# A change to a kernel

A Trainium2 kernel in raw Bass. Each change is traced through the code before it is run; then its result is given, and at the end why.

## The inputs

From the reference program:

~~~python
D_MODEL = 1024
BATCH = 1
SEQ = 1024
DEPTH = 2
DEC_BATCH = 8
DEC_SEQ = 4
PAST_LEN = 2048
PAGE_SIZE = 128
HEAD_DIM = 128
SB_HEADS = 12
BRANCH_WIDTH = 1536
MEM_HEADS = 4
MEM_WIDTH = 512
MIX_WIDTH = 2048
MEM_LEN = 256
POOL_WINDOWS = (2, 4, 8, 16)
POOL_GROUPS = 4
POOL_GROUP_WIDTH = 384
POOL_STATE_LEN = 15
POOL_IN_WIDTH = 4096
SB_IN_WIDTH = 7168
SB_BIAS_INIT = -7.0
Q_BLOCK = 128
RMS_EPS = 1e-6
N_POOL_LAYERS = (DEPTH + 1) // 2
N_SB_LAYERS = DEPTH // 2
kernel_name = "hybrid_pool_stickbreak_memory_decode_step"
_drawn_inputs = setup_inputs
def setup_inputs(seed: int = 0) -> dict:
    key = jax.random.key(seed)
    ks = jax.random.split(key, 21)
    f32 = jnp.float32
    n_pages = PAST_LEN // PAGE_SIZE
    n_used = DEC_BATCH * n_pages
    n_phys = n_used + n_used // 4
    def nrm(k, shape, scale=1.0):
        return jax.random.normal(k, shape, f32) * scale
    page_table = jax.random.permutation(ks[7], n_phys)[:n_used].reshape(DEC_BATCH, n_pages).astype(jnp.int32)
    return {
        "x_prompt": nrm(ks[0], (BATCH, SEQ, D_MODEL)),
        "x_sample": nrm(ks[1], (DEC_BATCH, DEC_SEQ, D_MODEL)),
        "cache_mem_k": nrm(ks[2], (DEPTH, DEC_BATCH, MEM_LEN, MEM_HEADS, HEAD_DIM)),
        "cache_mem_v": nrm(ks[3], (DEPTH, DEC_BATCH, MEM_LEN, MEM_HEADS, HEAD_DIM)),
        "state_pool": nrm(ks[4], (N_POOL_LAYERS, DEC_BATCH, POOL_STATE_LEN, BRANCH_WIDTH)),
        "cache_sb_k": nrm(ks[5], (N_SB_LAYERS, n_phys, PAGE_SIZE, SB_HEADS, HEAD_DIM)),
        "cache_sb_v": nrm(ks[6], (N_SB_LAYERS, n_phys, PAGE_SIZE, SB_HEADS, HEAD_DIM)),
        "page_table": page_table,
        "mem_prompt": nrm(ks[8], (BATCH, MEM_LEN, D_MODEL)),
        "norm_g": 1.0 + nrm(ks[9], (DEPTH, D_MODEL), 0.05),
        "w_in_pool": nrm(ks[10], (N_POOL_LAYERS, D_MODEL, POOL_IN_WIDTH), D_MODEL ** -0.5),
        "w_pool_grp": nrm(ks[11], (N_POOL_LAYERS, POOL_GROUPS, POOL_GROUP_WIDTH, POOL_GROUP_WIDTH), POOL_GROUP_WIDTH ** -0.5),
        "pool_scale": 1.0 + nrm(ks[12], (N_POOL_LAYERS, BRANCH_WIDTH), 0.05),
        "w_in_sb": nrm(ks[13], (N_SB_LAYERS, D_MODEL, SB_IN_WIDTH), D_MODEL ** -0.5),
        "sb_bias": SB_BIAS_INIT + nrm(ks[19], (N_SB_LAYERS, SB_HEADS), 0.3),
        "mem_norm_g": 1.0 + nrm(ks[14], (DEPTH, D_MODEL), 0.05),
        "w_mem_kv": nrm(ks[15], (DEPTH, D_MODEL, 2 * MEM_WIDTH), D_MODEL ** -0.5),
        "mem_q_g": 1.0 + nrm(ks[16], (DEPTH, HEAD_DIM), 0.05),
        "mem_k_g": 1.0 + nrm(ks[17], (DEPTH, HEAD_DIM), 0.05),
        "w_out": nrm(ks[18], (DEPTH, MIX_WIDTH, D_MODEL), MIX_WIDTH ** -0.5),
    }
def setup_inputs(seed=0):
    import zlib
    import numpy as np
    out = dict(_drawn_inputs(seed))
    spreads = {}
    factors = {'cache_sb_k': 3.065, 'pool_scale': 2.769, 'sb_bias': 8.0, 'mem_q_g': 8.0}
    for name, (base, spread) in spreads.items():
        noise = np.random.default_rng([zlib.crc32(name.encode()), seed]).standard_normal(out[name].shape)
        drawn = base * np.exp(spread * noise) if base else spread * noise
        out[name] = __import__('jax').numpy.asarray(drawn.astype(out[name].dtype))
    for name, factor in factors.items():
        out[name] = (out[name] * factor).astype(out[name].dtype)
    return out
~~~

## The kernel

This version passes the check below. Parts that the changes do not touch are left out, as marked.

~~~python
from contextlib import ExitStack
import concourse.bass as bass
from concourse import mybir
F32 = mybir.dt.float32
F32R = mybir.dt.float32r
I32 = mybir.dt.int32
ALU = mybir.AluOpType
ACT = mybir.ActivationFunctionType
AX_X = mybir.AxisListType.X
P = 128
D = 1024
KD = D // P
SEQ = 1024
NB_S, T_S = 8, 4
SAMPLES = NB_S * T_S
T = SEQ + SAMPLES
NT = 3
TT = T // NT
TILES = SEQ // P
LAST = T - P
HEADS, HD = 12, 128
BW = HEADS * HD
MH = 4
# ... lines 24 to 26 left out
GROUPS, GB = 4, 3
GW = GB * P
# ... lines 29 to 32 left out
EPS = 1e-6
# ... lines 34 to 37 left out
class Kit:
    def __init__(self, nc, ctx, tag, side=None):
        self.nc, self.ctx, self.tag, self.side, self.sems = nc, ctx, tag, side, []
        ctx.callback(self.release)
    def sb(self, name, shape, dt=F32):
        return self.ctx.enter_context(self.nc.sbuf_tensor(self.tag + name, shape, dt, side=self.side))
# ... lines 44 to 46 left out
    def sem(self, name):
        handle = self.nc.alloc_semaphore(name=self.tag + name)
        self.sems.append(handle)
        return handle
# ... lines 51 to 58 left out
HALF = T // 2
SUB = HALF // 2
K2 = KD // 2
RING, AHEAD = 8, 7
class Quads:
    TOKENS = {"P1": 0, "P2": 1, "P3": 2, "P4": 6, "P5": 5, "P6": 4, "P7": 3}
    def __init__(self, nc, k, c, i, src, columns):
        self.nc, self.k, self.i, self.src, self.columns, self.n = nc, k, i, src, columns, len(columns)
        self.full, self.lo = [], []
# ... lines 68 to 70 left out
        self.w_full, self.w_lo = self.two_kinds("w_lo", [P, RING, K2, P])
        self.wb = [c["w"][:, :, n * P:(n + 1) * P] for n in range(2)]
        self.wa = c["w"][:, :, 2 * P:3 * P]
        self.loaded_b = [k.sem(f"loaded_b{n}") for n in range(2)]
        self.loaded_a, self.combined, self.high, self.rest, self.done, self.copied, self.added = (
# ... lines 76 to 90 stand in the diff
                self.copy_at[p + 1, "P5"] = 2 * len(self.copy_at)
            if x in ("P2", "P3", "P7"):
                self.add_at[p, x] = 2 * len(self.add_at)
    def two_kinds(self, name, shape):
        full = self.k.sb(f"{name}_full", shape)
        return full, self.nc.alloc_sbuf_tensor_at(f"{self.k.tag}{name}", shape, F32R, offset=self.nc.sbuf_top)
    def allocate_tokens(self, n):
        full, lo = self.two_kinds(f"t_lo{n}", [P, K2, HALF])
        self.full.append(full)
        self.lo.append(lo)
    def raw(self, q, half):
        return self.full[{(0, 0): 0, (1, 0): 1, (1, 1): 2, (0, 1): 3}[q, half]]
    def allocate_rest(self):
        places = {n: self.k.sb(f"t_hi{n}", [P, K2, HALF], F32R) for n in (0, 1, 4, 2, 3, 5, 6)}
        self.hi = [places[n] for n in range(7)]
# ... lines 106 to 109 left out
    def load_b(self, sp, p):
        col = self.columns[p][1]
        if p >= 2:
            sp.wait_ge(self.rest, self.at[p - 2, "P4"] + 1)
        sp.dma_start(self.wb[p % 2], self.src[:, col:col + P].rearrange("(k p) n -> p k n", p=P)
                     ).then_inc(self.loaded_b[p % 2], 16)
    def load_a(self, sp, p):
        col = self.columns[p][0]
        if p:
            sp.wait_ge(self.rest, self.at[p - 1, "P3"] + 1)
        sp.dma_start(self.wa, self.src[:, col:col + P].rearrange("(k p) n -> p k n", p=P)).then_inc(self.loaded_a, 16)
# ... lines 121 to 127 left out
    def combine(self, gp, i):
        if i >= len(self.seq):
            return
        p, x = self.seq[i]
        a11, a12, a21, a22 = self.wa[:, 0:K2, :], self.wa[:, K2:KD, :], self.wb[p % 2][:, 0:K2, :], self.wb[p % 2][:, K2:KD, :]
        if x == "P5":
            if i >= RING:
# ... lines 135 to 141 stand in the diff
        if x == "P6":
            gp.wait_ge(self.combined, 4 * p + 2)
            gp.wait_ge(self.rest, self.at[p, "P1"] + 1)
            gp.tensor_tensor(a11, a22, a21, ALU.subtract).then_inc(self.combined, 1)
        if x == "P3":
            gp.wait_ge(self.combined, 4 * p + 3)
            gp.wait_ge(self.rest, self.at[p, "P2"] + 1)
            gp.tensor_tensor(a12, a12, a11, ALU.subtract).then_inc(self.combined, 1)
# ... lines 150 to 176 left out
    def token_first(self, dve, t):
        b11, b12, t1 = (self.full[n][:, :, self.token_columns(t)] for n in (0, 3, 5))
        dve.tensor_tensor(t1, b12, b11, ALU.subtract).then_inc(self.t_first, 1)
    def token_second(self, eng, t):
        b22, t1, t2 = (self.full[n][:, :, self.token_columns(t)] for n in (2, 5, 4))
        eng.wait_ge(self.t_first, t - 3)
        eng.tensor_tensor(t2, b22, t1, ALU.subtract).then_inc(self.t_second, 1)
    def token_others(self, gp, t):
        b21, b22, b12, t2, t4 = (self.full[n][:, :, self.token_columns(t)] for n in (1, 2, 3, 4, 6))
        gp.wait_ge(self.t_first, t - 3)
        gp.tensor_tensor(b12, b22, b12, ALU.subtract).then_inc(self.t_added, 1)
        gp.wait_ge(self.t_second, t - 3)
# ... lines 189 to 198 stand in the diff
            if t == 4:
                act.wait_ge(self.t_second, TILES - 3)
            if t in (0, 1, 2, 3, 6):
                act.wait_ge(self.t_added, 2 * (TILES - 3))
        act.activation(self.hi[t][:, :, cols], self.full[t][:, :, cols], ACT.Copy).then_inc(self.t_high, 1)
    def token_rest(self, dve, t, n, cols=slice(0, HALF)):
        dve.wait_ge(self.t_high, n)
        dve.tensor_tensor(self.lo[t][:, :, cols], self.full[t][:, :, cols], self.hi[t][:, :, cols].bitcast(F32), ALU.subtract
                          ).then_inc(self.t_rest, 1)
    def tokens_scalar(self, act, i):
# ... lines 209 to 221 stand in the diff
        pe.wait_ge(self.rest, i + 1)
# ... lines 223 to 229 stand in the diff
                pe.wait_ge(self.added, self.add_at[p - 1, "P2"] + n + 1)
            if x == "P2" and p:
                pe.wait_ge(self.copied, self.copy_at[p - 1, "P4"] + n + 1)
            if x in ("P6", "P3", "P7"):
                pe.wait_ge(self.copied, self.copy_at[p, {"P6": "P1", "P3": "P5", "P7": "P6"}[x]] + n + 1)
            if x == "P4":
                pe.wait_ge(self.added, self.add_at[p, "P7"] + n + 1)
            out, cols = self.bank(p, x)[n][:, 0:SUB], slice(n * SUB, (n + 1) * SUB)
# ... lines 238 to 248 left out
    def add(self, dve, p, x, target):
# ... lines 250 to 254 left out
def setup_phase(nc, c, A):
    with ExitStack() as ctx:
        k = Kit(nc, ctx, "s_")
        rows = k.sb("vector_rows", [P, P])
# ... lines 259 to 262 left out
        bank = k.ps("bank", 2)
        loaded, made, turned, kept, steps = (k.sem(n) for n in ("loaded", "made", "turned", "kept", "steps"))
        NV = 46
# ... lines 266 to 319 left out
    at = t * P
# ... lines 321 to 324 left out
def front_phase(nc, c, A, O, S, q, source):
    with ExitStack() as ctx:
        k = Kit(nc, ctx, "f_")
        NX, WC = 3, 2 * P
        x = k.sb("x", [P, NX, D])
        xn = k.sb("xn", [P, 2, D])
        grow = k.sb("grow", [P, D])
        ss = k.sb("ss", [P, 4, TILES + 1])
# ... lines 333 to 347 left out
        bank = k.ps("bank", 2)
        mb = k.ps("mb", 4)
        kb = k.ps("kb", 2)
        xl = [k.sem(f"xl{n}") for n in range(NX)]
# ... lines 352 to 355 left out
        N = TILES + 1
# ... lines 357 to 359 left out
        with nc.Block() as block:
# ... lines 361 to 412 left out
            def _(gp):
                def sums(t):
                    q.token_second(gp, t)
                    q.token_others(gp, t)
# ... lines 417 to 425 left out
            def _(act):
                def squares(t):
                    act.wait_ge(xl[t % NX], 32 * (t // NX + 1))
                    if t:
                        act.wait_ge(s["squared"], t)
                    else:
                        act.wait_ge(s["msq"], MJ)
                    act.activation(junk, x[:, t % NX, :], ACT.Square, accum_out=ss[:, 0, t:t + 1]).then_inc(s["squared"], 1)
                def root(g):
                    act.wait_ge(s["mean"], g + 1)
                    act.activation(ss[:, 2, tiles(g)], ss[:, 1, tiles(g)], ACT.Sqrt).then_inc(s["root"], 1)
                def evacuate(t):
                    act.wait_ge(s["turned"], 2 * t + 1)
                    for half, to, of, n in token_parts(t):
                        ins = act.activation(q.raw(0, half)[:, :, to:to + n], four(bank[0][:, :])[:, :, of:of + n], ACT.Copy)
                    ins.then_inc(s["hi"], 1)
# ... lines 442 to 549 left out
                    dve.wait_ge(s["squared"], tiles(g).stop)
# ... lines 551 to 554 left out
                    dve.reciprocal(ss[:, 3, tiles(g)], ss[:, 2, tiles(g)]).then_inc(s["inv"], 1)
# ... lines 556 to 563 left out
                def evacuate(t):
                    dve.wait_ge(s["turned"], 2 * t + 2)
                    for half, to, of, n in token_parts(t):
                        ins = dve.tensor_copy(q.raw(1, half)[:, :, to:to + n], four(bank[1][:, :])[:, :, of:of + n])
                    ins.then_inc(s["lo"], 1)
# ... lines 569 to 716 left out
                def turn(t):
                    pe.wait_ge(s["normed"], t + 1)
                    for half, free in enumerate((s["hi"], s["lo"])):
                        if t:
                            pe.wait_ge(free, t)
                        for kk in range(KD // 2):
                            at = half * KD // 2 + kk
                            ins = pe.transpose(bank[half][:, kk * P:(kk + 1) * P], xn[:, t % 2, at * P:(at + 1) * P],
                                               c["ident"][:, :])
                        ins.then_inc(s["turned"], 1)
# ... lines 727 to 756 left out
    def __init__(self, nc, k, c, A, S, i):
        self.nc, self.c, self.A, self.S, self.i = nc, c, A, S, i
        self.at = nc.sbuf_top - self.BELOW[i] - self.SIZE
        self.kl = [k.sem(f"kl{n}") for n in range(self.PAGES[i])]
        self.ql, self.rl, self.padded, self.ol, self.tail = (k.sem(n) for n in ("ql", "rl", "padded", "ol", "tail"))
# ... lines 762 to 789 left out
class QuerySquares:
    COLUMNS = TILES * MH + 1
    def __init__(self, k, c, sq, sqs, st):
        self.c, self.sq, self.sqs, self.st = c, sq, sqs, st
        self.squared, self.summed, self.scaled, self.rooted = (k.sem(n) for n in ("squared", "summed", "scaled", "rooted"))
        self.kept = k.sem("kept")
# ... lines 796 to 802 left out
    def sums(self, pe, h, bank):
        pe.wait_ge(self.squared, h + 1)
        for t in range(TILES):
            ins = pe.matmul(bank[:, t * MH + h:t * MH + h + 1], self.sq[h % 2][:, t * P:(t + 1) * P],
                            self.c["ones"][:, 0:1], start=True, stop=True)
        if h == MH - 1:
            ins = pe.matmul(bank[:, self.COLUMNS - 1:self.COLUMNS], self.sqs, self.c["ones"][:, 0:1], start=True, stop=True)
        ins.then_inc(self.summed, 1)
# ... lines 811 to 821 left out
    def store(self, sp, target):
        sp.wait_ge(self.scaled, 3)
        sp.dma_start(target, self.st[:, 0, :]).then_inc(self.kept, 16)
def pool_phase(nc, c, A, O, S, q, memory):
    with ExitStack() as ctx:
        k = Kit(nc, ctx, "p_")
        EXT = HIST + SEQ
        SX = HIST + T_S
        KEPT = HIST + SAMPLES
        order = (3, 2, 1, 0)
# ... lines 832 to 835 left out
        sums = [k.sb(f"sum{i}", [P, EXT]) for i in range(2)]
        ssum = [k.sb(f"ssum{i}", [P, NB_S, SX]) for i in range(2)]
        squares = QuerySquares(k, c, sums, ssum[0][:, :, :].rearrange("p b s -> p (b s)")[:, 0:P],
                               ssum[1][:, :, :].rearrange("p b s -> p (b s)")[:, 0:3 * QuerySquares.COLUMNS].rearrange(
                                   "p (a n) -> p a n", a=3))
# ... lines 841 to 843 left out
        tail = k.sb("tail", [KEPT, GW])
        q.allocate_banks(k)
        aux = k.ps("aux", 2)
# ... lines 847 to 1127 left out
        bank = k.ps("bank", 8)
# ... lines 1129 to 1134 left out
        sums = k.sb("sums", [P, 2, MH])
# ... lines 1136 to 1393 left out
class Arena:
    def __init__(self, nc, ctx, c, i):
        self.nc, self.k, self.c, self.i = nc, Kit(nc, ctx, f"ar{i}_", "right"), c, i
# ... lines 1397 to 1399 left out
        self.at = self.nc.sbuf_top
    def rounded(self, name, shape, at):
        return self.nc.alloc_sbuf_tensor_at(f"ar{self.i}_{name}", shape, F32R, offset=self.at + at)
class OutAhead:
    def __init__(self, nc, ctx, c, A, S, i, arena):
        self.k, self.c, self.A, self.S, self.i, self.arena = Kit(nc, ctx, f"of{i}_", "right"), c, A, S, i, arena
        self.order = list(range(KM)) if i == 0 else list(range(10)) + [12, 13, 14, 15, 10, 11]
        self.early, self.late = [([(0, 4), (4, 8), (8, 12)], (12, 16)), ([(0, 5), (5, 10), (12, 16)], (10, 12))][i]
    def allocate(self):
# ... lines 1409 to 1411 left out
        flat = self.c["w"][:, :, :].rearrange("p k n -> p (k n)")
# ... lines 1413 to 1424 left out
    def rows(self, sp, r, signal):
# ... lines 1426 to 1431 left out
        for at in range(SPLIT):
# ... lines 1433 to 1437 left out
        for at in range(SPLIT, RAW):
# ... lines 1439 to 1469 left out
class NormTurned:
    def __init__(self, nc, k, c, A, S, begun):
        self.c, self.A, self.S, self.x1, self.tok = c, A, S, S["x1"], S["tok"]
        self.grow = k.sb("grow", [P, D])
        self.ss = k.sb("ss", [P, 4, TILES + 1])
        eight = lambda a: a.rearrange("p (k t) -> p k t", k=KD)
        self.stage, self.other = (eight(w) for w in begun.w[0:2])
        self.rows, self.xn = begun.w[2][0:SAMPLES, :], begun.w[3]
        self.new = begun.w[4][:, 0:K2 * P].rearrange("p (k t) -> p k t", k=K2)
        self.bank = k.ps("tbank", 2)
        self.gl, self.squared, self.mean, self.root, self.inv, self.normed, self.turned, self.hi, self.lo, self.summed, \
# ... lines 1481 to 1489 stand in the diff
    def cut(self, t):
        return {4: HALF - 4 * P}.get(t, 0)
    def load_gain(self, sp):
        sp.dma_start(self.grow[:, :], self.A["norm_g"][1].partition_broadcast(P)).then_inc(self.gl, 16)
    def load_rows(self, sp):
        sp.dma_start(self.rows, self.x1[SEQ:T, :]).then_inc(self.rl, 16)
    def load_other(self, sp, t):
        n, cut = self.at[t], self.cut(t)
        wide, a = self.width(t) - cut, t * P + cut - HALF
        sp.wait_ge(self.stored, 16 * self.stores(n))
        for h in range(2):
            sp.dma_start(self.other[:, K2 * h:K2 * h + K2, 0:wide], self.tok[h, :, :, a:a + wide].rearrange("k p t -> p k t")
                         ).then_inc(self.ol, 16)
    def store(self, sp, t):
# ... lines 1504 to 1519 left out
    def squares(self, act, t, x):
        n, w = self.at[t], self.width(t)
        if n:
            act.wait_ge(self.turned, 2 * n)
        if t == TILES:
            act.wait_ge(self.rl, 16)
        act.activation(self.xn[0:w, :], x, ACT.Square, accum_out=self.ss[0:w, 0, t:t + 1]).then_inc(self.squared, 1)
    def mean_of(self, dve, t):
        n, w = self.at[t], self.width(t)
        dve.wait_ge(self.squared, n + 1)
        dve.tensor_scalar(self.ss[0:w, 1, t:t + 1], self.ss[0:w, 0, t:t + 1], 1.0 / D, EPS, ALU.mult, ALU.add
                          ).then_inc(self.mean, 1)
    def root_of(self, act, t):
        n, w = self.at[t], self.width(t)
        act.wait_ge(self.mean, n + 1)
        act.activation(self.ss[0:w, 2, t:t + 1], self.ss[0:w, 1, t:t + 1], ACT.Sqrt).then_inc(self.root, 1)
    def normed_of(self, dve, t, x):
        n, w = self.at[t], self.width(t)
        dve.wait_ge(self.root, n + 1)
        dve.reciprocal(self.ss[0:w, 3, t:t + 1], self.ss[0:w, 2, t:t + 1]).then_inc(self.inv, 1)
        dve.wait_ge(self.inv, n + 1)
        if n == 0:
            dve.wait_ge(self.gl, 16)
        dve.scalar_tensor_tensor(out=self.xn[0:w, :], in0=x, scalar=self.ss[0:w, 3, t:t + 1], in1=self.grow[0:w, :],
                                 op0=ALU.mult, op1=ALU.mult).then_inc(self.normed, 1)
    def turn(self, pe, t):
        n, w = self.at[t], self.width(t)
        pe.wait_ge(self.normed, n + 1)
        for half, free in enumerate((self.hi, self.lo)):
            if n:
                pe.wait_ge(free, n)
            for kk in range(K2):
                at = half * K2 + kk
                ins = pe.transpose(self.bank[half][:, kk * P:kk * P + w], self.xn[0:w, at * P:(at + 1) * P],
                                   self.c["ident"][0:w, 0:w])
            ins.then_inc(self.turned, 1)
    def evacuate(self, eng, t, half):
        n, w = self.at[t], self.width(t)
        eng.wait_ge(self.turned, 2 * n + half + 1)
        if n:
            eng.wait_ge(self.stored, 16 * self.stores(n))
        to = self.stage[:, K2 * half:K2 * half + K2, 0:w]
        of = self.bank[half][:, :].rearrange("p (k t) -> p k t", k=K2)[:, :, 0:w]
        if half:
            eng.tensor_copy(to, of).then_inc(self.lo, 1)
        else:
            eng.activation(to, of, ACT.Copy).then_inc(self.hi, 1)
    def sums(self, dve, t):
        n, cut, wide, m = self.at[t], self.cut(t), self.width(t), self.with_sums.index(t)
        w = wide - cut
        b12, b22 = self.stage[:, 0:K2, cut:wide], self.stage[:, K2:KD, cut:wide]
        b11, b21, t2 = self.other[:, 0:K2, 0:w], self.other[:, K2:KD, 0:w], self.new[:, :, 0:w]
        dve.wait_ge(self.ol, 32 * (m + 1))
        dve.wait_ge(self.hi, n + 1)
        dve.wait_ge(self.lo, n + 1)
        dve.tensor_tensor(b11, b12, b11, ALU.subtract).then_inc(self.summed, 1)
        dve.wait_ge(self.summed, 4 * m + 1)
        dve.tensor_tensor(t2, b22, b11, ALU.subtract).then_inc(self.summed, 1)
# ... lines 1578 to 1583 stand in the diff
        w, wl, y = begun.w, begun.wl, begun.y
        w_hi = begun.w_hi + [k.sb(f"w_hi{n}", [P, D], F32R) for n in range(SPLIT, KM)]
        w_lo = begun.w_lo + [k.sb(f"w_lo{n}", [P, D], F32R) for n in range(SPLIT, KM)]
        y_hi = [begun.y_hi, k.sb("y_hi1", [P, KM, P], F32R)]
# ... lines 1588 to 1592 left out
        bank = k.ps("bank", 4)
        sbank = k.ps("sbank")
        xl = [k.sem(f"xl{n}") for n in range(2)]
        ol = [k.sem(f"ol{n}") for n in range(2)]
        s = {n: k.sem(n) for n in "yl yhi ylo ready added xsl made sadded stored".split()}
        N = TILES
        yT = S[f"yT{i}"]
        norm = NormTurned(nc, k, c, A, S, begun) if i == 0 else None
        tok = lambda t: t * P
        part_of = lambda t: slice(0, KM) if t else slice(*begun.late)
        with nc.Block() as block:
            @block.sync
            def _(sp):
# ... lines 1606 to 1628 left out
                for t in range(N):
                    if norm and t:
                        norm.store(sp, t - 1)
                        if t == 3:
                            sp.wait_ge(s["stored"], 16 * CT)
                            norm.load_rows(sp)
# ... lines 1635 to 1641 stand in the diff
                    if norm and t + 2 < N:
                        sp.wait_ge(norm.normed, norm.at[t] + 1)
                    if t + 2 < N:
                        load_y(t + 2)
                    if t == 1:
                        sp.wait_ge(s["sadded"], 1)
                        for m in range(CT):
# ... lines 1649 to 1656 stand in the diff
            @block.scalar
            def _(act):
                def part(t):
# ... lines 1660 to 1663 left out
                    act.activation(y_hi[t % 2][:, r, :], y[:, r, :], ACT.Copy).then_inc(s["yhi"], 1)
                for at in range(SPLIT, KM):
                    if at == RAW:
                        part(0)
                    if at == KM - 3:
                        part(1)
# ... lines 1670 to 1676 stand in the diff
                            act.wait_ge(s["made"], KM)
                        norm.squares(act, t, x[:, t % 2, :])
# ... lines 1679 to 1685 stand in the diff
                        norm.root_of(act, TILES)
                        norm.evacuate(act, TILES, 0)
            @block.vector
            def _(dve):
# ... lines 1690 to 1702 left out
                for t in range(N):
                    if t == 1:
                        dve.wait_ge(s["xsl"], 16 * CT)
                        dve.wait_ge(s["made"], KM)
                        dve.tensor_tensor(xs[:, :], sbank[:, 0:DC], xs[:, :], ALU.add).then_inc(s["sadded"], 1)
                    dve.wait_ge(xl[t % 2], 16 * (t // 2 + 1))
                    for half in range(2):
# ... lines 1710 to 1721 stand in the diff
                    if norm and t == 5:
                        norm.mean_of(dve, TILES)
                        norm.normed_of(dve, TILES, norm.rows)
                        norm.evacuate(dve, TILES, 1)
                        norm.sums(dve, TILES)
            @block.tensor
            def _(pe):
# ... lines 1729 to 1741 left out
                for t in range(N):
# ... lines 1743 to 1748 left out
                    for at, kk in enumerate(begun.order):
# ... lines 1750 to 1759 left out
                        for half in range(2):
                            n = slice(half * 512, (half + 1) * 512)
                            ins = product3(pe, bank[2 * (t % 2) + half][:, :], y_hi[t % 2][:, kk, :],
                                           y_lo[t % 2][:, kk, :], w_hi[at][:, n], w_lo[at][:, n],
# ... lines 1764 to 1771 stand in the diff
        stage = k.sb("stage", [P, 2, 2, T])
        rows = k.sb("rows", [P, 2, TILES, P])
        sq = [k.sb(f"sq{n}", [P, T]) for n in range(2)]
        squares = QuerySquares(k, c, sq, k.sb("sqs", [P, P])[:, :], k.sb("st", [P, 3, QuerySquares.COLUMNS]))
# ... lines 1776 to 1781 stand in the diff
        kinds = SB_KINDS
        target = {"mq": S["mq1"], "mg": S["mg1"], "q": S["qT"], "k": S["kT"], "gate": S["gT"]}
        turns = [p for p, (kind, h) in enumerate(kinds) if kind in ("k", "v")]
        gates = [p for p, (kind, h) in enumerate(kinds) if kind in ("gate", "mg")]
        stored = lambda p: sum(kinds[o][0] != "v" for o in range(p % 2, p, 2))
        weights_at = lambda i: {0: (4,), 1: (5, 6), 2: (7, 8), 3: (9, 10)}.get(i, (i + AHEAD,))
        place = lambda p, blk, half: stage[:, p % 2, blk, half * HALF:(half + 1) * HALF]
        with nc.Block() as block:
            @block.sync
            def _(sp):
                def store_rows(r):
# ... lines 1793 to 1795 left out
                    sp.wait_ge(s["rowed"], 3 * r + 3)
                    sp.dma_start(prompt[0, 0, :, h, :].rearrange("(t p) d -> p t d", p=P), rows[:, r % 2, :, :]
                                 ).then_inc(rl[r % 2], 16)
# ... lines 1799 to 1813 stand in the diff
                    q.loads(sp, i + AHEAD - 1)
                    kind, h = kinds[p]
                    if x == "P4":
                        if p in gates:
                            sp.wait_ge(s["gated"], 2 * gates.index(p) + 2)
                        sp.wait_ge(q.added, q.add_at[p, "P7"] + 2)
                        sp.wait_ge(q.copied, q.copy_at[p, "P4"] + 2)
# ... lines 1821 to 1845 left out
            def _(gp):
                for j in range(AHEAD + 1):
                    q.combine(gp, j)
# ... lines 1849 to 1854 stand in the diff
                            squares.square(gp, 2 * p + blk, stage[:, p % 2, blk, :])
                gp.wait_ge(q.done, 2 * q.at[q.n - 1, "P6"] + 2)
                memory.pad(gp)
            @block.scalar
            def _(act):
                def first(p):
                    if p >= 2:
                        if p < 4:
                            act.wait_ge(squares.squared, 2 * p - 2)
                        act.wait_ge(sl[p % 2], 32 * stored(p))
                        if p - 2 in turns:
                            act.wait_ge(s["turned"], 6 * turns.index(p - 2) + 6)
# ... lines 1867 to 1878 stand in the diff
                    gate = p in gates
                    if x == "P5" and p == 0:
                        first(0)
                    if x == "P1":
                        q.copy(act, p, x, place(p, 0, 0), ACT.Copy)
# ... lines 1884 to 1897 left out
            def _(dve):
                def rows_out(r):
                    if r >= 2:
                        dve.wait_ge(rl[r % 2], 32 * (r // 2))
                    for half in range(2):
                        dve.wait_ge(s["turned"], 3 * r + half + 1)
                        dve.tensor_copy(rows[:, r % 2, 4 * half:4 * half + 4, :],
                                        aux[half][:, :].rearrange("p (t d) -> p t d", t=4)).then_inc(s["rowed"], 1)
                def new_out(r):
                    dve.wait_ge(s["turned"], 3 * r + 3)
# ... lines 1908 to 1919 stand in the diff
                    if x == "P2":
                        q.add(dve, p, x, place(p, 0, 0))
                        if p - 1 in turns:
                            new_out(2 * turns.index(p - 1) + 1)
                    if x == "P3":
# ... lines 1925 to 1937 left out
            def _(pe):
                def turn_rows(r):
# ... lines 1940 to 1945 left out
                    for half in range(2):
                        for t in range(4):
                            ins = pe.transpose(aux[half][:, t * P:(t + 1) * P],
                                               stage[:, p % 2, blk, (4 * half + t) * P:(4 * half + t + 1) * P],
                                               c["ident"][:, :])
                        ins.then_inc(s["turned"], 1)
                def turn_new(r):
                    p, blk = turns[r // 2], r % 2
                    pe.wait_ge(s["rowed"], 3 * r + 1)
# ... lines 1955 to 1960 stand in the diff
                    if (p, x) in ((1, "P7"), (2, "P7")):
                        squares.sums(pe, 2 * p - 1, aux[1])
                    if x == "P5" and p - 1 in turns:
# ... lines 1964 to 1979 left out
PG = 4
HH = HEADS // 2
NV, NK = 4, 7
# ... lines 1983 to 1987 left out
class StickAhead:
    def __init__(self, nc, ctx, c, A, O, S, arena, out):
        self.arena, self.out = arena, out
        self.k, self.c, self.A, self.O, self.S = Kit(nc, ctx, "bf_", "right"), c, A, O, S
    def allocate(self):
# ... lines 1993 to 1995 left out
        flat = self.c["w"][:, :, :].rearrange("p k n -> p (k n)")
# ... lines 1997 to 2007 left out
    def allocate_rest(self, k):
# ... lines 2009 to 2011 left out
        NC_ = HEADS * SAMPLES
# ... lines 2013 to 2017 left out
        at = (u // 8) * PAGES + PG * group(u)[0] + x
# ... lines 2019 to 2022 left out
        i, at = value_page(n)
# ... lines 2024 to 2027 left out
    def fetch_first(self, sp):
        A, S = self.A, self.S
# ... lines 2030 to 2044 left out
    def fetch_rest(self, sp):
        O, S = self.O, self.S
# ... lines 2047 to 2056 left out
def stick_phase(nc, c, A, O, S, begun):
# ... lines 2058 to 2071 left out
    NC_ = HEADS * SAMPLES
# ... lines 2073 to 2088 left out
    order = []
# ... lines 2090 to 2095 left out
        for half in range(2):
# ... lines 2097 to 2123 left out
    with ExitStack() as ctx:
# ... lines 2125 to 2163 left out
        gl = [k.sem(f"gl{n}") for n in range(2)]
# ... lines 2165 to 2168 left out
        zn, xn = (new(vpage[NV - 1][:, n * NC_:(n + 1) * NC_], SAMPLES) for n in range(2, 4))
# ... lines 2170 to 2425 left out
                def turn(u, x):
                    n = PG * (u // 2) + x
                    if u % 2 == 0:
                        dve.wait_ge(kl[n % NK], 16 * (n // NK + 1))
                    if x == 0 and u >= 2:
                        dve.wait_ge(s["kr"], u - 1)
                    dve.transpose(kt[u % 2][:, :, :, x * Q:(x + 1) * Q].rearrange("p h f j -> p (h f) j"),
                                  kpage[n % NK][:, u % 2 * HH * HD:(u % 2 + 1) * HH * HD].rearrange(
                                      "p (f j) -> p f j", j=Q)).then_inc(s["ktr"], 1)
# ... lines 2435 to 2612 left out
                def sums(b):
                    pe.wait_ge(s["dzev"], b + 1)
                    pe.wait_ge(s["dspr"], b + 1)
                    pe.matmul(sbank[b % 2][:, 0:BC], c["suffix"][:, :], dsp[:, b % 2, :], start=True, stop=False)
                    pe.wait_ge(s["rr"], b + 1)
                    pe.matmul(sbank[b % 2][:, 0:BC], c["ones"][:, :], dr[:, b % 2, :], start=False, stop=True
                              ).then_inc(s["dc"], 1)
# ... lines 2620 to 2678 left out
def program(nc, A, O):
    S = {n: nc.dram_tensor(f"scratch_{n}", shape, F32, kind="Internal").ap() for n, shape in (
# ... lines 2681 to 2685 left out
        c = {"ident": k.sb("ident", [P, P]), "ones": k.sb("ones", [P, P]), "suffix": k.sb("suffix", [P, P]),
             "before": k.sb("before", [P, P]), "neg": k.sb("neg", [P, P]),
             "keep_new": k.sb("keep_new", [SAMPLES, SAMPLES]), "neg_new": k.sb("neg_new", [SAMPLES, SAMPLES]),
             "short": k.sb("short", [P, GROUPS, 16]), "vec": k.sb("vec", [P, 46]),
             "rowb": k.sb("rowb", [P, 2 * HD + HEADS])}
# ... lines 2691 to 2696 left out
        flat = lambda a: a.rearrange("b t d -> (b t) d")
        tile = lambda t: slice(t * P, (t + 1) * P)
        ends = ((lambda t: A["x_prompt"][0, tile(t), :], lambda t: S["x1"][tile(t), :], flat(A["x_sample"]), S["x1"][SEQ:T, :]),
                (lambda t: S["x1"][tile(t), :], lambda t: O["y_prompt"][0, tile(t), :], S["x1"][SEQ:T, :], flat(O["y_sample"])))
# ... lines 2701 to 2735 left out
def kernel(**inputs):
# ... lines 2737 to 2741 left out
    arrays, A, O = {}, {}, {}
    for name in _INS:
        a = _np.ascontiguousarray(inputs[name])
        arrays[f"in_{name}_dram"] = a
        A[name] = nc.dram_tensor(f"in_{name}_dram", a.shape, _mybir.dt.from_np(a.dtype), kind="ExternalInput").ap()
    for name, shape in _OUTS:
        O[name] = nc.dram_tensor(f"out_{name}_dram", shape, _mybir.dt.float32, kind="ExternalOutput").ap()
# ... lines 2749 to 2751 left out
~~~

## The check

Each version is built for the chip and then run in the instruction-level simulator with its race detector on. The run must end, and the outputs must be finite and agree with the reference within bounds. A version can fail by a data race, a semaphore race, a deadlock, NaN or inf, wrong values, a read of memory that it has not written, or a refusal by the build. The simulator fills memory that was never written with NaN and refuses most reads of bytes that still belong to an earlier tile. The race detector takes semaphore waits and drains, with what follows from them, as order. Queue order serves between TensorE's matmuls and transposes, except in the row-tile case below; on another engine it does not order a compute instruction's write after an earlier compute instruction's read, whatever the distance. It also counts as data races, when nothing orders them, two engines on one PSUM bank and 32-partition quadrant, reads included; two matmuls from different row tiles of one tiling mode into one bank and quadrant; and two Pool instructions in which different Q7 cores both read or both write the same 16 partitions, the cores being counted from each operand's start partition. A wait on an engine's compute instruction covers its earlier compute instructions. Most reads of SBUF or PSUM bytes last written under another tensor's name are refused, padding included.

## Change 1, to the kernel above

~~~diff
--- before.py
+++ after.py
@@ -76,15 +76,17 @@
             k.sem(n) for n in ("loaded_a", "combined", "high", "rest", "done", "copied", "added"))
         self.t_first, self.t_second, self.t_added, self.t_high, self.t_rest = (
             k.sem(n) for n in ("t_first", "t_second", "t_added", "t_high", "t_rest"))
-        self.fetched = [k.sem(f"fetched{n}") for n in range(8)] if i else None
+        self.fetched = [k.sem(f"fetched{n}") for n in range(9)] if i else None
         self.seq = []
-        for p in range(self.n):
+        if i:
+            self.seq += [(0, x) for x in ("P1", "P2", "P5", "P6", "P3", "P7")]
+        for p in range(1 if i else 0, self.n):
             self.seq += [(p, "P5")] + [(p - 1, "P4")] * (p > 0) + [(p, x) for x in ("P1", "P2", "P6", "P3", "P7")]
         self.seq.append((self.n - 1, "P4"))
         self.at = {x: i for i, x in enumerate(self.seq)}
-        self.copy_at, self.add_at = {(0, "P5"): 0}, {}
+        self.copy_at, self.add_at = {}, {}
         for p, x in self.seq:
-            if x in ("P1", "P6"):
+            if x in ("P1", "P6") or (p, x) == (0, "P5"):
                 self.copy_at[p, x] = 2 * len(self.copy_at)
             if x == "P4":
                 self.copy_at[p, x] = 2 * len(self.copy_at)
@@ -135,7 +137,7 @@
                 gp.wait_ge(self.done, 2 * (i - RING) + 2)
             gp.wait_ge(self.loaded_b[p % 2], 16 * (p // 2 + 1))
             gp.tensor_tensor(self.w_full[:, i % RING, :, :], a21, a22, ALU.add).then_inc(self.combined, 1)
-        if x == "P1":
+        if x == "P1" and not (p == 0 and self.i) or (p, x, self.i) == (0, "P5", 1):
             gp.wait_ge(self.combined, 4 * p + 1)
             gp.wait_ge(self.loaded_a, 16 * (p + 1))
             gp.tensor_tensor(a21, a11, a21, ALU.subtract).then_inc(self.combined, 1)
@@ -189,10 +191,15 @@
         gp.tensor_tensor(t4, b21, t2, ALU.subtract).then_inc(self.t_added, 1)
     def token_fetch(self, sp, tok, t, cols=slice(0, HALF)):
         sp.dma_start(self.full[t][:, :, cols], tok[t, :, :, cols].rearrange("k p t -> p k t")
-                     ).then_inc(self.fetched[7 if cols.start else t], 16)
+                     ).then_inc(self.fetched[7 if cols.start == SUB else t], 16)
     def token_high(self, act, t, cols=slice(0, HALF)):
         if self.i:
-            act.wait_ge(self.fetched[7 if cols.start else t], 16)
+            if cols.start:
+                act.wait_ge(self.fetched[7 if t == 0 else 8], 16 if t == 0 else 32)
+            else:
+                act.wait_ge(self.fetched[t], 16 if t in (0, 1, 5) else 32)
+            if t >= 2 and (t != 5 or cols.start):
+                act.wait_ge(self.tail.summed, 4)
         else:
             if t == 5 and cols.start == 0:
                 act.wait_ge(self.t_first, TILES - 3)
@@ -209,13 +216,14 @@
         if i == 0:
             for n in range(2):
                 self.token_high(act, 5, slice(n * SUB, (n + 1) * SUB))
-        for t in {0: (0, 1), 1: (4,), 2: (2,), 3: (3,), 4: (6,)}.get(i, ()):
+        for t in ({2: (2,), 3: (3,), 4: (6,)} if self.i else {0: (0, 1), 1: (4,), 2: (2,), 3: (3,), 4: (6,)}).get(i, ()):
             self.token_high(act, t)
     def tokens_vector(self, dve, i):
         if i == 0:
             for n in range(2):
                 self.token_rest(dve, 5, n + 1, slice(n * SUB, (n + 1) * SUB))
-        for t, n in {0: ((0, 3), (1, 4)), 1: ((4, 5),), 2: ((2, 6),), 3: ((3, 7),), 4: ((6, 8),)}.get(i, ()):
+        for t, n in ({2: ((2, 7),), 3: ((3, 8),), 4: ((6, 9),)} if self.i else
+                     {0: ((0, 3), (1, 4)), 1: ((4, 5),), 2: ((2, 6),), 3: ((3, 7),), 4: ((6, 8),)}).get(i, ()):
             self.token_rest(dve, t, n)
     def product(self, pe, i):
         p, x = self.seq[i]
@@ -223,7 +231,8 @@
         t = self.TOKENS[x]
         for n in range(2):
             if p == 0:
-                pe.wait_ge(self.t_rest, {"P5": n + 1, "P1": 3, "P2": 4, "P6": 5, "P3": 6, "P7": 7, "P4": 8}[x])
+                pe.wait_ge(self.t_rest, ({"P1": n + 1, "P2": 3, "P5": n + 4, "P6": 6, "P3": 7, "P7": 8, "P4": 9} if self.i else
+                                         {"P5": n + 1, "P1": 3, "P2": 4, "P6": 5, "P3": 6, "P7": 7, "P4": 8})[x])
             if x == "P5" and p:
                 pe.wait_ge(self.added, self.add_at[p - 1, "P3"] + n + 1)
             if x == "P1" and p:
@@ -1481,9 +1490,9 @@
             self.stored, self.ol, self.rl, self.first = (k.sem(n) for n in (
                 "n_gl", "n_squared", "n_mean", "n_root", "n_inv", "n_normed", "n_turned", "n_hi", "n_lo", "n_summed", "n_stored",
                 "n_ol", "n_rl", "n_first"))
-        self.order = [0, 1, 2, 3, 4, 5, TILES, 6, 7]
+        self.order = [0, 1, 2, 3, 4, 5, TILES, 6]
         self.at = {t: n for n, t in enumerate(self.order)}
-        self.with_sums = [4, 5, TILES, 6, 7]
+        self.with_sums = [4, 5, TILES, 6]
         self.stores = lambda n: 2 * min(n, 5) + 5 * max(n - 4, 0)
     def width(self, t):
         return SAMPLES if t == TILES else P
@@ -1578,6 +1587,66 @@
         dve.tensor_tensor(b12, b22, b12, ALU.subtract).then_inc(self.summed, 1)
         dve.wait_ge(self.summed, 4 * m + 2)
         dve.tensor_tensor(b21, b21, t2, ALU.subtract).then_inc(self.summed, 1)
+class LastTile:
+    T0 = TILES - 1
+    COLS = slice((TILES - 1) * P - HALF, TILES * P - HALF)
+    def __init__(self, k, c, A, S, q, x, xn, grow, other, bank):
+        self.c, self.A, self.S, self.q, self.x, self.xn, self.grow, self.bank = c, A, S, q, x, xn, grow, bank
+        self.other = other[:, 0:KD * P].rearrange("p (k t) -> p k t", k=KD)
+        self.ss = k.sb("last_ss", [P, 4])
+        self.xl, self.gl, self.ol, self.squared, self.mean, self.root, self.inv, self.normed, self.turned, self.hi, self.lo, \
+            self.summed = (k.sem(n) for n in ("lt_xl", "lt_gl", "lt_ol", "lt_squared", "lt_mean", "lt_root", "lt_inv", "lt_normed",
+                                              "lt_turned", "lt_hi", "lt_lo", "lt_summed"))
+    def load(self, sp):
+        sp.dma_start(self.x, self.S["x1"][self.T0 * P:(self.T0 + 1) * P, :]).then_inc(self.xl, 16)
+        sp.dma_start(self.grow, self.A["norm_g"][1].partition_broadcast(P)).then_inc(self.gl, 16)
+    def load_other(self, sp):
+        for h in range(2):
+            sp.dma_start(self.other[:, K2 * h:K2 * h + K2, :], self.S["tok"][h, :, :, self.COLS].rearrange("k p t -> p k t")
+                         ).then_inc(self.ol, 16)
+    def squares(self, act):
+        act.wait_ge(self.xl, 16)
+        act.activation(self.xn, self.x, ACT.Square, accum_out=self.ss[:, 0:1]).then_inc(self.squared, 1)
+    def root_of(self, act):
+        act.wait_ge(self.mean, 1)
+        act.activation(self.ss[:, 2:3], self.ss[:, 1:2], ACT.Sqrt).then_inc(self.root, 1)
+    def mean_of(self, dve):
+        dve.wait_ge(self.squared, 1)
+        dve.tensor_scalar(self.ss[:, 1:2], self.ss[:, 0:1], 1.0 / D, EPS, ALU.mult, ALU.add).then_inc(self.mean, 1)
+    def normed_of(self, dve):
+        dve.wait_ge(self.root, 1)
+        dve.reciprocal(self.ss[:, 3:4], self.ss[:, 2:3]).then_inc(self.inv, 1)
+        dve.wait_ge(self.inv, 1)
+        dve.wait_ge(self.gl, 16)
+        dve.scalar_tensor_tensor(out=self.xn, in0=self.x, scalar=self.ss[:, 3:4], in1=self.grow, op0=ALU.mult, op1=ALU.mult
+                                 ).then_inc(self.normed, 1)
+    def turn(self, pe):
+        pe.wait_ge(self.normed, 1)
+        for half in range(2):
+            for kk in range(K2):
+                at = half * K2 + kk
+                ins = pe.transpose(self.bank[half][:, kk * P:(kk + 1) * P], self.xn[:, at * P:(at + 1) * P], self.c["ident"][:, :])
+            ins.then_inc(self.turned, 1)
+    def evacuate(self, eng, half):
+        eng.wait_ge(self.turned, half + 1)
+        to = self.q.raw(half, 1)[:, :, self.COLS]
+        of = self.bank[half][:, :].rearrange("p (k t) -> p k t", k=K2)
+        if half:
+            eng.tensor_copy(to, of).then_inc(self.lo, 1)
+        else:
+            eng.activation(to, of, ACT.Copy).then_inc(self.hi, 1)
+    def sums(self, dve):
+        b22, b12, t2, t1, t4 = (self.q.full[n][:, :, self.COLS] for n in (2, 3, 4, 5, 6))
+        b11, b21 = self.other[:, 0:K2, :], self.other[:, K2:KD, :]
+        dve.wait_ge(self.ol, 32)
+        dve.wait_ge(self.hi, 1)
+        dve.wait_ge(self.lo, 1)
+        dve.tensor_tensor(t1, b12, b11, ALU.subtract).then_inc(self.summed, 1)
+        dve.wait_ge(self.summed, 1)
+        dve.tensor_tensor(t2, b22, t1, ALU.subtract).then_inc(self.summed, 1)
+        dve.tensor_tensor(b12, b22, b12, ALU.subtract).then_inc(self.summed, 1)
+        dve.wait_ge(self.summed, 2)
+        dve.tensor_tensor(t4, b21, t2, ALU.subtract).then_inc(self.summed, 1)
 def out_phase(nc, c, A, S, i, source, target, sample_in, sample_out, begun):
     with ExitStack() as ctx:
         k = Kit(nc, ctx, f"o{i}_")
@@ -1635,7 +1704,7 @@
                         if t == 6:
                             norm.load_other(sp, TILES)
                             norm.store(sp, TILES)
-                        if t >= 4:
+                        if 4 <= t < N - 1:
                             norm.load_other(sp, t)
                     sp.wait_ge(s["added"], 2 * t + 2)
                     sp.dma_start(target(t), x[:, t % 2, :]).then_inc(ol[t % 2], 16)
@@ -1649,8 +1718,7 @@
                             sp.dma_start(sample_out[:, m * DC:(m + 1) * DC], xs[m * SAMPLES:(m + 1) * SAMPLES, :]
                                          ).then_inc(s["stored"], 16)
                 if norm:
-                    norm.store(sp, N - 1)
-                    sp.wait_ge(norm.stored, 16 * norm.stores(N + 1))
+                    sp.wait_ge(norm.stored, 16 * norm.stores(N))
                 sp.wait_ge(s["stored"], 16 * CT)
                 for n in range(2):
                     sp.wait_ge(ol[n], 16 * ((N - n + 1) // 2))
@@ -1670,7 +1738,7 @@
                     act.wait_ge(wl[at % RAW], 16 * (at // RAW + 1))
                     act.activation(w_hi[at][:, :], w[at % RAW], ACT.Copy).then_inc(begun.whi, 1)
                 for t in range(N):
-                    if norm:
+                    if norm and t < N - 1:
                         act.wait_ge(s["added"], 2 * t + 2)
                         if t == 0:
                             act.wait_ge(begun.wlo, KM)
@@ -1679,7 +1747,7 @@
                         norm.root_of(act, t)
                     if t + 2 < N:
                         part(t + 2)
-                    if norm:
+                    if norm and t < N - 1:
                         norm.evacuate(act, t, 0)
                     if norm and t == 5:
                         norm.squares(act, TILES, norm.rows)
@@ -1710,12 +1778,12 @@
                         dve.wait_ge(s["ready"], 2 * t + half + 1)
                         a = x[:, t % 2, half * 512:(half + 1) * 512]
                         dve.tensor_tensor(a, bank[2 * (t % 2) + half][:, :], a, ALU.add).then_inc(s["added"], 1)
-                    if norm:
+                    if norm and t < N - 1:
                         norm.mean_of(dve, t)
                         norm.normed_of(dve, t, x[:, t % 2, :])
                     if t + 2 < N:
                         rest(t + 2)
-                    if norm:
+                    if norm and t < N - 1:
                         norm.evacuate(dve, t, 1)
                         if t >= 4:
                             norm.sums(dve, t)
@@ -1764,8 +1832,6 @@
                                            at == 0, at == KM - 1)
                             if at == KM - 1:
                                 ins.then_inc(s["ready"], 1)
-                if norm:
-                    norm.turn(pe, N - 1)
 def in_phase(nc, c, A, O, S, q, memory):
     with ExitStack() as ctx:
         k = Kit(nc, ctx, "i_")
@@ -1776,6 +1842,9 @@
         new = k.sb("new", [SAMPLES, 2, P])
         q.allocate_banks(k)
         aux = k.ps("aux", 2)
+        flat = rows[:, :, :, :].rearrange("p r t d -> p (r t d)")
+        last = LastTile(k, c, A, S, q, flat[:, 0:D], flat[:, D:2 * D], sq[0][:, 0:D], sq[1], aux)
+        q.tail = last
         sl = [k.sem(f"sl{n}") for n in range(2)]
         rl = [k.sem(f"rl{n}") for n in range(2)]
         s = {n: k.sem(n) for n in "gated turned rowed".split()}
@@ -1799,15 +1868,24 @@
                     sp.dma_start(sample[0, :, :, h, :].rearrange("b t d -> (b t) d"), new[:, r % 2, :]
                                  ).then_inc(rl[r % 2], 16)
                 memory.place("mp")
+                q.load_a(sp, 0)
+                for n in range(2):
+                    q.token_fetch(sp, S["tok"], 0, slice(n * SUB, (n + 1) * SUB))
+                last.load(sp)
+                q.token_fetch(sp, S["tok"], 1)
                 q.load_b(sp, 0)
-                for n in range(2):
-                    q.token_fetch(sp, S["tok"], 5, slice(n * SUB, (n + 1) * SUB))
-                q.load_a(sp, 0)
-                for t in (0, 1):
-                    q.token_fetch(sp, S["tok"], t)
-                q.load_b(sp, 1)
-                for t in (4, 2, 3, 6):
-                    q.token_fetch(sp, S["tok"], t)
+                last.load_other(sp)
+                left, right = slice(0, last.COLS.start), slice(last.COLS.stop, HALF)
+                q.token_fetch(sp, S["tok"], 5, slice(0, SUB))
+                sp.dma_start(q.full[5][:, :, SUB:left.stop], S["tok"][5, :, :, SUB:left.stop].rearrange("k p t -> p k t")
+                             ).then_inc(q.fetched[8], 16)
+                sp.dma_start(q.full[5][:, :, right], S["tok"][5, :, :, right].rearrange("k p t -> p k t")
+                             ).then_inc(q.fetched[8], 16)
+                for n, t in enumerate((4, 2, 3, 6)):
+                    if n == 1:
+                        q.load_b(sp, 1)
+                    for cols in (left, right):
+                        q.token_fetch(sp, S["tok"], t, cols)
                 for j in range(AHEAD - 1):
                     q.loads(sp, j)
                 for i, (p, x) in enumerate(q.seq):
@@ -1849,6 +1927,7 @@
                 for i, (p, x) in enumerate(q.seq):
                     q.combine(gp, i + AHEAD + 1)
                     if (p, x) in ((0, "P4"), (1, "P4")):
+                        gp.wait_ge(last.summed, 4)
                         for blk in range(2):
                             gp.wait_ge(q.added, q.add_at[p, "P7"] + 2)
                             gp.wait_ge(q.copied, q.copy_at[p, "P4"] + 2)
@@ -1867,12 +1946,17 @@
                     q.copy(act, p, "P5", place(p, 1, 1), ACT.Copy)
                 q.round(act, 0)
                 for n in range(2):
-                    q.token_high(act, 5, slice(n * SUB, (n + 1) * SUB))
+                    q.token_high(act, 0, slice(n * SUB, (n + 1) * SUB))
                 q.round(act, 1)
-                q.token_high(act, 0)
+                last.squares(act)
+                last.root_of(act)
+                q.token_high(act, 1)
                 q.round(act, 2)
-                q.token_high(act, 1)
+                q.token_high(act, 5, slice(0, SUB))
+                last.evacuate(act, 0)
                 q.round(act, 3)
+                q.token_high(act, 5, slice(SUB, HALF))
+                q.token_high(act, 4)
                 for i, (p, x) in enumerate(q.seq):
                     for j in weights_at(i):
                         q.round(act, j)
@@ -1908,12 +1992,18 @@
                     dve.tensor_copy(new[:, r % 2, :], aux[0][0:SAMPLES, 0:P]).then_inc(s["rowed"], 1)
                 q.remainder(dve, 0)
                 for n in range(2):
-                    q.token_rest(dve, 5, n + 1, slice(n * SUB, (n + 1) * SUB))
+                    q.token_rest(dve, 0, n + 1, slice(n * SUB, (n + 1) * SUB))
                 q.remainder(dve, 1)
-                q.token_rest(dve, 0, 3)
+                last.mean_of(dve)
+                last.normed_of(dve)
+                q.token_rest(dve, 1, 3)
                 q.remainder(dve, 2)
-                q.token_rest(dve, 1, 4)
+                q.token_rest(dve, 5, 4, slice(0, SUB))
+                last.evacuate(dve, 1)
+                last.sums(dve)
                 q.remainder(dve, 3)
+                q.token_rest(dve, 5, 5, slice(SUB, HALF))
+                q.token_rest(dve, 4, 6)
                 for i, (p, x) in enumerate(q.seq):
                     for j in weights_at(i):
                         q.remainder(dve, j)
@@ -1955,6 +2045,8 @@
                     pe.transpose(aux[0][0:SAMPLES, 0:P], stage[:, p % 2, blk, SEQ:T], c["ident"][:, :]
                                  ).then_inc(s["turned"], 1)
                 for i, (p, x) in enumerate(q.seq):
+                    if i == 2:
+                        last.turn(pe)
                     q.product(pe, i)
                     if (p, x) in ((1, "P6"), (2, "P6")):
                         squares.sums(pe, 2 * p - 2, aux[1])
~~~

### Trace

1. Hunks in order.
 - `Quads`: `fetched` grows from 8 to 9. For `i` = 1 the sequence starts P1, P2, P5, P6, P3, P7, and `copy_at` follows it.
 - `combine`: for p = 0, i = 1 the a21 update moves from P1 to P5.
 - `token_fetch`/`token_high`: new indices and thresholds, and a wait on `tail.summed`.
 - `tokens_scalar`/`tokens_vector`/`product`: new `t_high` and `t_rest` counts.
 - `NormTurned`: tile 7 leaves `order` and `with_sums`.
 - `LastTile`: new; 12 semaphores and a [P, 4] buffer, with views of `rows`, `sq` and `aux`.
 - `out_phase`: all work on tile 7's norm is removed.
 - `in_phase`: loads, ACT, DVE, PE and Pool gain the last tile's work.

2. Constants: T = 1056, HALF = 528, SUB = 264. `COLS` = 896−528 .. 1024−528 = 368..496, `left` = 0..368, `right` = 496..528.
 Does scratch `tok` cover what is fetched? In the second half, tile 4 gives 0..112, tile 5 gives 112..240, tile 6 gives 240..368 and the samples give 496..528. Slots 0 and 1 are first-half tokens 0..527, which tiles 0 to 4 cover. `load_other` reads `tok[0]` and `tok[1]` at 368..496, which are tokens of tiles 2 and 3. Nothing unwritten is fetched, given that `store` (body left out) stores by tile as before.

3. Out phase counts. `stores(8)` = 2·5 + 5·4 = 30. By tile this is four tiles of 2, tile 4 with 7, and three more of 5: 8+7+15 = 30. `norm.store(sp, t - 1)` reaches tile 6 at t = 7, and TILES is stored at t = 6.
 Does anything still index `at[7]`? The sync wait is under `t + 2 < N`; the ACT and DVE calls are under `t < N - 1`; `load_other` is under `4 <= t < N - 1`; PE's last `turn(pe, N - 1)` is gone. PE's loop turns lie in lines left out; the removed tail call suggests a one-tile lag, with tile 6 turned in trip 7. The target store still waits `added` 16 at t = 7, and the ends wait on `ol`, so x1 is complete before the next phase.

4. Copy numbering. For i = 1, `copy_at` gives (0,P1) = 0, (0,P5) = 2, (0,P6) = 4, (0,P4) = 6, (1,P5) = 8. ACT issues `q.copy` for P1 at trip 0 and `first(0)` (P5's copy) at trip 2, which is the same order. `first` holds waits only for p ≥ 2, so the P1 copy of p = 0 loses none. PE's P6 waits `copied` 1 and 2, and P3 waits 3 and 4; both match. For i = 0 the sequence begins (0,P5), so `copy_at` is 0 there as before.

5. Weight combining. Pool at j = 0 and 1 does no in-place work on a21. At j = 2 it writes `w_full[:, 2]` = a21 + a22 (`combined` 1), waits 1 and `loaded_a` 16, and writes a21 = a11 − a21 (`combined` 2). P6 waits 2 and `rest` ≥ 1 and overwrites a11; P3 waits 3 and `rest` ≥ 2 and overwrites a12. P1 and P2 still round the raw a11 and a12, since `rest` counts their remainders as 1 and 2. The numbering 4p+1..4p+4 is kept. `round` and `remainder` are left out, but a wait on any of `loaded_a`, `combined` 1 or `combined` 2 can be met without ACT or DVE progress.

6. Fetch thresholds. t = 0: `fetched[0]` 16 and `fetched[7]` 16 (start 264). t = 1: 16. t = 5: `fetched[5]` 16 for 0..264, and two DMAs on `fetched[8]`, waited at 32. t = 4, 2, 3, 6: left starts at 0 and right at 496, neither is SUB, so both add to `fetched[t]`, waited at 32. Each wait demands the full total, so one DMA's partial increments cannot stand in for another's. This follows the DMA page of the Trainium skill, where only the full count shows that all the data landed.

7. High and rest counts. ACT order is 0a, 0b, 1, 5a, 5b, 4, then 2, 3, 6: `t_high` 1..9. DVE waits 1, 2, 3, 4, 5, 6, 7, 8, 9 in the same order. PE: P1 takes 1 and 2, P2 takes 3, P5 takes 4 and 5, P6 takes 6, P3 7, P7 8, P4 9. All agree.

8. Is there a cycle across the last tile? ACT squares needs only DMA. DVE `mean_of` follows remainder 1; ACT root follows; DVE normed comes before `token_rest(1, 3)`. PE runs products 0 and 1 (`t_rest` up to 3), then `turn` before product 2. ACT evacuates half 0 after `token_high(5, 0..264)`; DVE evacuates half 1 after rest 4, then does its sums. ACT's 5b waits `summed` 4, which needs only `hi`, already issued. Round 3 and remainder 3 need Pool's P6 combine, which needs `rest` 1. Sync posts all fetches and `load_b(1)` before any blocking load. No cycle appears in the printed lines.

9. `sums` values. `raw(0, 1)` is `full[3]` (b12) and `raw(1, 1)` is `full[2]` (b22). t1 = b12−b11 into 5, t2 = b22−t1 into 4, b12 = b22−b12, t4 = b21−t2 into 6: the same as `token_first`, `token_second` and `token_others`. The wait at `summed` 1 orders the in-place write of b12 after its read, and 2 orders t4 after t2.

10. In-place `lo` over `full`. `token_rest(5, 4)` rewrites only columns 0..264 under `lo`, while `sums` writes 368..496 of `full[5]`. Later rests of 2 to 6 follow `t_high`, whose ACT producers waited `summed` 4, so DVE's reads and writes in `sums` are ordered before. The COLS gap is filled under the name `full` before ACT reads it. That closes.

11. Borrowed buffers. `rows` has 2·8·128 = 2048 columns: x in 0..1024, xn in 1024..2048. Does `rows_out` overwrite them early? It waits `s["turned"]` from PE, which is later on PE's queue than `last.turn`; PE itself waited `normed`, and `squared` lies behind that. `sq[0]` (gain) and `sq[1]` (other) are rewritten by Pool only after `gp.wait_ge(last.summed, 4)`, which covers the earlier DVE reads.

12. `aux`. ACT reads bank 0 after `turned` 1 while PE writes bank 1, a different bank. DVE reads bank 1 after `turned` 2. The printed later uses are `squares.sums` at p ≥ 1 and row turning; PE by then has passed P6's `t_rest` 6, which DVE issued after waiting `hi` and `lo`. So both reads precede the next write.

13. Operands and space. Transposes are fp32 128×128 into a 2 KiB bank; PSUM reads are by ACT and DVE; scalars are [P, 1] with `inv` waited. `last_ss` adds 16 bytes per partition, and 13 semaphores are added in this phase; the totals cannot be formed, as the allocations are partly left out.

14. Weighing: no fault was found. The riskiest new access is Pool's and `rows_out`'s reuse of the borrowed `sq` and `rows`; `gp.wait_ge(last.summed, 4)` closes the first and the `s["turned"]` chain the second. What remains is in unseen lines: `round`, the loads and the space. The forecast is that the version passes.

Verdict before the run: it passes the check (chance of passing: 82 in 100).

### Result

The version passed the check.

## Why change 1 passed

A near version failed with a semaphore race:

~~~text
SemaphoreRace: Activation (I-9339) waits for semaphore $130 h1_fetched7 >= 16, which can be met by SP (I-8643) (incremented it to 16) and also by SP (I-8652) (incremented it to 48): on hardware the wait may pass after either.
~~~

From that version to this one:

~~~diff
--- before.py
+++ after.py
@@ -77,5 +77,5 @@
         self.t_first, self.t_second, self.t_added, self.t_high, self.t_rest = (
             k.sem(n) for n in ("t_first", "t_second", "t_added", "t_high", "t_rest"))
-        self.fetched = [k.sem(f"fetched{n}") for n in range(8)] if i else None
+        self.fetched = [k.sem(f"fetched{n}") for n in range(9)] if i else None
         self.seq = []
         if i:
@@ -196,5 +196,5 @@
         if self.i:
             if cols.start:
-                act.wait_ge(self.fetched[7], 16 if t == 0 else 48)
+                act.wait_ge(self.fetched[7 if t == 0 else 8], 16 if t == 0 else 32)
             else:
                 act.wait_ge(self.fetched[t], 16 if t in (0, 1, 5) else 32)
@@ -1879,7 +1879,7 @@
                 q.token_fetch(sp, S["tok"], 5, slice(0, SUB))
                 sp.dma_start(q.full[5][:, :, SUB:left.stop], S["tok"][5, :, :, SUB:left.stop].rearrange("k p t -> p k t")
-                             ).then_inc(q.fetched[7], 16)
+                             ).then_inc(q.fetched[8], 16)
                 sp.dma_start(q.full[5][:, :, right], S["tok"][5, :, :, right].rearrange("k p t -> p k t")
-                             ).then_inc(q.fetched[7], 16)
+                             ).then_inc(q.fetched[8], 16)
                 for n, t in enumerate((4, 2, 3, 6)):
                     if n == 1:
~~~

The place most easily broken is the fetch of `full[0]` and `full[5]`, which is cut into pieces posted on different semaphores. The second piece of `full[0]` (start `SUB`) posts to `fetched[7]`; the two pieces of `full[5]` right of `SUB` post to another, `fetched[8]`. The line that keeps it right is `act.wait_ge(self.fetched[7 if t == 0 else 8], 16 if t == 0 else 32)`: each wait asks for everything its semaphore ever receives.

In the near version all three DMAs posted to `fetched[7]`, with waits at 16 and 48. The message says that the wait for `h1_fetched7 >= 16` can be met by an SP increment to 16 and also by one to 48. The first is likely the `full[0]` piece and the second the last `full[5]` piece; the message gives only instruction ids. Nothing makes SP hold the later DMAs back until ACT's wait has passed, or until the increments that this wait counts have arrived.

The rule comes from the message and from the Trainium skill's DMA page: DMAs in flight that share a semaphore can fill each other's count, since each engine's increment lands by itself. `range(9)` supplies the separate semaphore.

On a chip. No chip run of this version is shown, and a pass in the simulator leaves that open.

The trace in hindsight. The forecast was right. Step 6 decided it: it recounted `fetched[7]` at 16, `fetched[8]` at 32 and the other totals, and gave the right reason, that each wait demands the full total.

Step 13 is false where it says "13 semaphores are added in this phase". `LastTile` creates 12; the thirteenth, the ninth `fetched`, is made in the constructor of `Quads`, whose `i` = 1 object is handed to `in_phase` as `q`. Thirteen is the total that the change adds, not the number made in that phase. Step 8 is also too narrow where it says that `summed` 4 "needs only `hi`": `sums` waits for `ol` and `lo` as well, but neither depends on ACT's 5b, so no cycle follows.

Steps 2, 3 and 14 leaned on lines left out: the body of `store`, PE's lagged turn, `round`, the loads and the space. The pass settles these for the checker.

To carry over. When one transfer is split into several DMAs and nothing orders the later ones after the earlier wait or after the increments it counts, give each separately awaited group its own semaphore and check that every wait equals the group's full total; a shared semaphore with a lower, earlier threshold can then be met by the later DMAs.
